# A change to a kernel

A Trainium2 kernel in Tile. Each change is traced through the code before it is run; then its result is given, and at the end why.

## The inputs

From the reference program:

~~~python
D_MODEL = 1024
BATCH = 1
SEQ = 256
DEPTH = 2
GRID_W = 64
CTX_LEN = 256
MIX_HALF = D_MODEL // 2
RET_HEADS = 4
RET_DV = MIX_HALF // RET_HEADS
RET_DK = RET_DV // 2
RET_DECAY_BASE = 5
GLA_HEADS = 4
GLA_DV = MIX_HALF // GLA_HEADS
GLA_DK = GLA_DV // 2
GLA_GATE_RANK = 16
GLA_GATE_TAU = 16.0
SCAN_CHUNK = 64
RET_QK = RET_HEADS * RET_DK
RET_V = RET_HEADS * RET_DV
GLA_QK = GLA_HEADS * GLA_DK
GLA_V = GLA_HEADS * GLA_DV
EVEN_SPLITS = (RET_QK, RET_QK, RET_V, RET_V, GLA_QK, GLA_QK, GLA_V, GLA_V, 2 * GLA_GATE_RANK)
EVEN_PROJ = 2 * RET_QK + 2 * RET_V + 2 * GLA_QK + 2 * GLA_V + 2 * GLA_GATE_RANK
ATT_HEAD_DIM = 64
ATT_Q_HEADS = D_MODEL // ATT_HEAD_DIM
ATT_GROUP = 4
ATT_KV_HEADS = ATT_Q_HEADS // ATT_GROUP
WINDOW = 128
ATT_BLOCK = 128
ATT_QW = ATT_Q_HEADS * ATT_HEAD_DIM
ATT_KVW = ATT_KV_HEADS * ATT_HEAD_DIM
ATT_PROJ = ATT_QW + 2 * ATT_KVW
ROPE_BASE = 10000.0
D_FF = 4 * D_MODEL
DEEPNORM_ALPHA = (2.0 * DEPTH) ** 0.25
LN_EPS = 1e-5
RMS_EPS = 1e-6
def setup_inputs(seed=0):
    out = dict(first_inputs(seed))
    for name, value in second_inputs(seed + 1).items():
        if name != "x":
            out[name + "_2"] = value
    return out
def setup_inputs(seed=0):
    import zlib
    import numpy as np
    out = dict(_drawn_inputs(seed))
    spreads = {}
    factors = {'ev_gla_gk_b': 8.0,
     'ev_gla_norm_g': 8.0,
     'od_sink': 8.0,
     'norm1_g_2': 4.004,
     'norm2_g_2': 7.382,
     'lb_logits_2': 7.178,
     'rec_out_g_2': 8.0,
     'q_norm_g_2': 8.0,
     'k_norm_g_2': 8.0,
     'idx_k_norm_g_2': 6.263,
     'idx_k_norm_b_2': 7.14,
     'attn_out_g_2': 8.0,
     'b_rg_2': 8.0,
     'b_re_2': 28.753}
    for name, (base, spread) in spreads.items():
        noise = np.random.default_rng([zlib.crc32(name.encode()), seed]).standard_normal(out[name].shape)
        drawn = base * np.exp(spread * noise) if base else spread * noise
        out[name] = __import__('jax').numpy.asarray(drawn.astype(out[name].dtype))
    for name, factor in factors.items():
        out[name] = (out[name] * factor).astype(out[name].dtype)
    return out
~~~

## The kernel

This version passes the check below. Parts that the changes do not touch are left out, as marked.

~~~python
import math
from contextlib import ExitStack
import numpy as np
import concourse.bass as bass
import concourse.tile as tile
from concourse import mybir
F32 = mybir.dt.float32
F32R = mybir.dt.float32r
BF = mybir.dt.bfloat16
I32 = mybir.dt.int32
AF = mybir.ActivationFunctionType
OP = mybir.AluOpType
# ... lines 13 to 18 left out
def shape_constants():
# ... lines 20 to 53 left out
    for h in (64, 32, 16, 8, 4, 2, 1):
        base = (i // (2 * h)) * 2 * h
        last = base + h - 1
        second = i > last
        a = i[:, None]
        m_ = np.where(second[None, :], (a > last[None, :]) & (a <= i[None, :]), (a > i[None, :]) & (a <= last[None, :]))
        lev.append(m_)
        msk.append((base[:, None] == base[None, :]) & ~second[:, None] & second[None, :])
    msk.append(np.eye(128))
# ... lines 63 to 80 left out
COFF = {}
# ... lines 82 to 88 left out
def emit(tc, I, out, taps=None, stop=None):
# ... lines 90 to 95 left out
    pe, ve, ac, po, sy = nc.tensor, nc.vector, nc.scalar, nc.gpsimd, nc.sync
    cp = st.enter_context(tc.tile_pool(name="const", bufs=1))
# ... lines 98 to 106 left out
    def pst(tag, shape=(128, 512)):
        return psum["pool"].tile(list(shape), F32, name=nm(tag + "_"), tag=tag, bufs=psum["tags"][tag])
# ... lines 109 to 120 left out
    def mt(tag, shape=(128, 512), dt=F32):
        return misc["pool"].tile(list(shape), dt, name=nm(tag + "_"), tag=tag, bufs=misc["tags"][tag])
# ... lines 123 to 135 left out
    def mmps(shape=(128, 512)):
        return pst("g", shape)
    def xps(shape=(128, 512)):
        return pst("x", shape)
# ... lines 140 to 165 left out
    def rsqrt(o, i, eps, scale=None):
        if scale is None:
            ve.tensor_scalar(o, i, eps, None, op0=OP.add)
        else:
            ve.tensor_scalar(o, i, scale, eps, op0=OP.mult, op1=OP.add)
# ... lines 171 to 204 left out
    class Opnd:
        def __init__(self, ntok, nk=8):
# ... lines 207 to 209 left out
            self.hi = [h4() for _ in range(g)]
            self.lo = [h4() for _ in range(g)]
# ... lines 212 to 217 left out
            g, j = divmod(k, self.per)
            return self._v(self.hi[g])[:, j:j + nk, c0:c1], self._v(self.lo[g])[:, j:j + nk, c0:c1]
        def __getitem__(self, k):
            return self.pair(k)
    def kview(w2d, k0, nk, c0, ncol):
        return w2d[k0 * 128:(k0 + nk) * 128, c0:c0 + ncol].rearrange("(k p) f -> p k f", p=128)
    def c128(c):
        return slice(c * 128, (c + 1) * 128)
    def mm3(ps, ah, al, bh, bl, start, stop):
        pe.matmul(ps, ah, bh, start=start, stop=False)
        pe.matmul(ps, ah, bl, start=False, stop=False)
        pe.matmul(ps, al, bh, start=False, stop=stop)
    def gemm_f(w2d, c0, ncol, aT, ntok, evac, pairs=False):
        nm_ = ncol // 128
        ps = [mmps((128, ntok)) for _ in range(nm_)]
        for half in range(2):
            w = wsplit(wload(kview(w2d, half * 4, 4, c0, ncol)), pairs)
            for m in range(nm_):
                ms = slice(m * 128, (m + 1) * 128)
                for k in range(4):
                    ah, al = aT[half * 4 + k]
                    mm3(ps[m], w[k][0][:, ms], w[k][1][:, ms], ah[:, :ntok], al[:, :ntok],
                        half == 0 and k == 0, half == 1 and k == 3)
                if half == 1:
                    evac(m, ps[m])
    def mm_t(ps, aT, tsl, k, w, start, stop, cs=slice(None)):
        ah, al = aT[k]
        pe.matmul(ps, ah[:, tsl], w[0][:, cs], start=start, stop=False)
        pe.matmul(ps, ah[:, tsl], w[1][:, cs], start=False, stop=False)
        pe.matmul(ps, al[:, tsl], w[0][:, cs], start=False, stop=stop)
    def gemm_t(w2d, c0, ncol, aT, toks, evac):
        ps = {t: mmps((128, ncol)) for t in toks}
        for half in range(2):
            w = wsplit(wload(kview(w2d, half * 4, 4, c0, ncol)))
            for t in toks:
                for k in range(4):
                    mm_t(ps[t], aT, c128(t), half * 4 + k, w[k], half == 0 and k == 0, half == 1 and k == 3)
                if half == 1:
                    evac(t, ps[t])
    crow = t1()[:24, :128]
    ac.dma_start(crow[0:8], I["c"].rearrange("b (k p) -> (b k) p", p=128))
    ac.dma_start(crow[8:16], I["c_ctx"].rearrange("(k p) -> k p", p=128))
    ac.dma_start(crow[16:24], I["c_2"].rearrange("b (k p) -> (b k) p", p=128))
    csil = t1()[:24, :128]
    act(csil, crow, AF.Silu)
    cps = xps((128, 24))
    pe.transpose(cps, csil, ident[:24, :24])
    cT1 = cp.tile([128, 8, 32], F32, name="cT1")
    cT2 = cp.tile([128, 8, 32], F32, name="cT2")
    po.memset(cT1, 0.0)
    po.memset(cT2, 0.0)
    ve.tensor_copy(cT1[:, :, 0], cps[:, 0:8])
    ve.tensor_copy(cT1[:, :, 1], cps[:, 8:16])
    ve.tensor_copy(cT2[:, :, 0], cps[:, 16:24])
    brA = cp.tile([96, 128], F32, name="brA")
    brB = cp.tile([48, 128], F32, name="brB")
    ac.dma_start(brA, I["b_mod"].rearrange("i (j p) -> (i j) p", p=128))
    ac.dma_start(brB, I["b_ada_2"].rearrange("i (j p) -> (i j) p", p=128))
# ... lines 276 to 285 stand in the diff
                      skip_group_check=True, tile_position=(0, 32 * a))
        for half in range(2):
            v = wload(kview(w2d, half * 4, 4, blk * 512, 512))
            for k in range(4):
                for a in range(4):
                    pe.matmul(ps[32 * a:32 * a + 32, :], cT[:, half * 4 + k, :], v[:, k, c128(a)], start=False,
                              stop=half == 1 and k == 3, skip_group_check=True, tile_position=(0, 32 * a))
# ... lines 293 to 311 stand in the diff
    for s, nme in enumerate(("x", "ctx")):
        for a in range(2):
            t_ = t4()
            ac.dma_start(t_, I[nme][0, a * 128:(a + 1) * 128, :])
            xin.append(t_)
    def affine_split(ps, dst, k, nk, c0, n, sc, bi):
        h = t2()
        hv = h[:, :nk * n].rearrange("p (a b) -> p a b", a=nk)
        for j in range(nk):
            act(hv[:, j], ps[:, j], AF.Identity, scale=sc[:, k + j:k + j + 1], bias=bi[:, k + j:k + j + 1])
        hi, lo = dst.span(k, nk, c0, c0 + n)
        split(hv, hi, lo, heng=ve)
    def transpose_in(srcs, dst, c0, sc, bi, ks=range(0, 8, 2)):
        for k in ks:
            ps = xps((128, 2, 256))
            for j in range(2):
                for a in range(2):
                    pe.transpose(ps[:, j, a * 128:(a + 1) * 128], srcs[a][:, (k + j) * 128:(k + j + 1) * 128], ident)
            affine_split(ps, dst, k, 2, c0, 256, sc, bi)
    W = I["ev_w_in"][0]
    TOK = (0, 1, 2, 3)
    vb = {}
    s1 = cp.tile([128, 2, 8], F32, name="s1_0")
    hT = Opnd(512)
    vps = {t: mmps() for t in TOK}
    for half in range(2):
        mods(0, half)
        mods(0, 2 + half)
        for r in (1, 0):
            ve.tensor_scalar_add(s1[:, r, 4 * half:4 * half + 4], cfm[0][:, r, 8 + 4 * half:12 + 4 * half], 1.0)
            transpose_in(xin[2 * r:2 * r + 2], hT, 256 * r, s1[:, r], vec(0, 0, r), ks=(4 * half, 4 * half + 2))
        w = wsplit(wload(kview(W, half * 4, 4, 2048, 512)))
        for t in TOK:
            for k in range(4):
                mm_t(vps[t], hT, c128(t), half * 4 + k, w[k], half == 0 and k == 0, half == 1 and k == 3)
    for t in TOK:
        if t % 2 == 0:
            big = t4()
        vb[t] = big[:, (t % 2) * 512:(t % 2) * 512 + 512]
        act(vb[t], vps[t], AF.Copy)
    if stop == "h":
        st.close()
        return
    cload_into(t4(), ["gla_f", "gla_b", "below"])
    th = cp.tile([128, 8], F32, name="th")
    ac.dma_start(th, bass.AP(tensor=I["ev_ret_theta"].tensor, offset=I["ev_ret_theta"].offset, ap=[[0, 128], [1, 8]]))
    lg = cp.tile([128, 8], F32, name="lg")
    ex, u, mk, num = sm((128, 8)), sm((128, 8)), sm((128, 8)), sm((128, 8))
    act(ex, th, AF.Exp)
    act(u, ex, AF.Identity, scale=-1.0, bias=one)
    act(lg, u, AF.Ln)
    ve.tensor_scalar(mk, u, 1.0, None, op0=OP.is_equal)
    ve.tensor_sub(num, lg, mk)
    ve.tensor_mul(num, num, ex)
    ve.tensor_scalar(u, u, -1.0, None, op0=OP.add)
    ve.tensor_sub(u, u, mk)
    ve.reciprocal(u, u)
    ve.scalar_tensor_tensor(lg, num, -1.0, u, op0=OP.mult, op1=OP.mult)
# ... lines 370 to 392 left out
    def ev_gate(i):
        def f(t, ps):
            g = e2()
            act(g, ps, AF.Tanh, scale=0.5)
            ve.scalar_tensor_tensor(g, g, 1.0, ps, op0=OP.add, op1=OP.mult)
# ... lines 398 to 400 left out
    def rms_head(o_ps):
# ... lines 402 to 406 left out
        ve.tensor_reduce(ss, sq.rearrange("p (a b) -> p a b", a=4), axis=AX.X, op=OP.add)
        rsqrt(ss, ss, 4e-6, 4.0 / 128)
        return o, ss
    def gate_head(o, ss, gi, gcol, grow, kchunk):
# ... lines 411 to 419 left out
        ps = xps()
# ... lines 421 to 425 left out
    def av_ps(A_x, A_c, v, head):
        o = xps((128, 4, 128))
        hs = slice(head * 128, (head + 1) * 128)
        for t in range(4):
            terms = []
            if t < 2:
                for sb in range(2):
                    terms.append((A_x[:, sb, t * 128:(t + 1) * 128], v[sb][:, hs]))
            for sb in range(2):
                terms.append((A_c[sb][:, t * 128:(t + 1) * 128], v[2 + sb][:, hs]))
# ... lines 436 to 445 left out
    ps = xps()
# ... lines 447 to 455 left out
    for t in range(4):
        zp = xps()
# ... lines 458 to 461 left out
        ve.tensor_scalar(mn, zp, 0.0, None, op0=OP.min)
        ve.scalar_tensor_tensor(nab, mn, 2.0, zp, op0=OP.mult, op1=OP.subtract)
# ... lines 464 to 466 left out
        la.append(mn)
    gemm_f(W, 1536, 512, hT, 512, ev_f(qb, kb, 0.125, 1.0))
    mods_rows(0, 4)
    mods_rows(0, 5)
# ... lines 471 to 474 left out
    for blk in range(2):
        q, k = qb[blk], kb[blk]
        V = []
        for d in range(2):
# ... lines 479 to 484 left out
            for c in (2, 3, 0, 1):
                ps = xps()
                pe.matmul(ps[:, :384], la[c][:, d * 256 + blk * 128:d * 256 + blk * 128 + 128], G, start=True, stop=True)
# ... lines 488 to 502 left out
            V.append((qI, kI, qL, kL, qX, kX))
        for hd in range(2):
            head = 2 * blk + hd
            pr = slice(64 * hd, 64 * hd + 64)
            (fqI, fkI, fqL, fkL, fqX, fkX), (bqI, bkI, bqL, bkL, bqX, bkX) = V
            pc = [xps(), xps()]
            px = xps((128, 2, 256))
            pb = xps((128, 4, 128))
# ... lines 511 to 534 left out
            heads.append(rms_head(o))
# ... lines 536 to 538 left out
    for blk in (6, 8):
        mods(0, blk)
    gemm_f(W, 0, 512, hT, 512, ev_f(qa, ka, 1.0, 0.125))
    for blk in (7, 9):
        mods(0, blk)
    gemm_t(W, 512, 512, hT, TOK, ev_t(va))
    mods_rows(0, 10)
    mods_rows(0, 11)
# ... lines 547 to 551 left out
    def ret_decay(head):
# ... lines 553 to 557 left out
        ve.scalar_tensor_tensor(DI, CT["rdm"], lb, DI, op0=OP.mult, op1=OP.add)
# ... lines 559 to 563 left out
    def ret_scores(head):
        blk, hd = divmod(head, 2)
# ... lines 566 to 570 left out
        for sb in range(2):
            pc = xps()
            pe.matmul(pc, ka[blk][pr, 256 + 128 * sb:384 + 128 * sb], qa[blk][pr, :], start=True, stop=True)
            ve.tensor_mul(Ac[sb][:, :256], pc[:, :256], DX[:, sb, :])
            ve.tensor_mul(Ac[sb][:, 256:], pc[:, 256:], DI[:, sb, :])
        px = xps((128, 2, 256))
        for sb in range(2):
            pe.matmul(px[:, sb, :], ka[blk][pr, 128 * sb:128 * sb + 128], qa[blk][pr, :256], start=True, stop=True)
        ve.tensor_mul(Ax, px, DI)
        att[head] = Ax, Ac
    ret_decay(0)
    ret_scores(0)
    ret_decay(1)
    for head in range(4):
        if head < 3:
            ret_scores(head + 1)
        if head < 2:
            ret_decay(head + 2)
        heads.append(rms_head(av_ps(*att[head], va, head)))
    for h_, (o, ss) in enumerate(heads):
        gate_head(o, ss, 0, h_ * 128, None, h_)
    for k in range(8):
        tap(f"yT{k}", yT[k][0].bitcast(F32))
        tap(f"yL{k}", yT[k][1].bitcast(F32))
    prow = t1()[:64, :128]
    ac.dma_start(prow[0:32], I["ln_g"].rearrange("i j (k p) -> (i j k) p", p=128))
    ac.dma_start(prow[32:64], I["ln_b"].rearrange("i j (k p) -> (i j k) p", p=128))
    ps = xps((128, 64))
    pe.transpose(ps, prow, ident[:64, :64])
    pcol = cp.tile([128, 2, 2, 2, 8], F32, name="pcol")
    ve.tensor_copy(pcol.rearrange("p g i j k -> p (g i j k)"), ps)
    def sc_bias(i, j, cs, cb, name, nrow=2):
        s_ = cp.tile([128, nrow, 8], F32, name=name + "s")
        b_ = cp.tile([128, nrow, 8], F32, name=name + "b")
        for r in range(nrow):
            ve.tensor_scalar_add(b_[:, r], cs[r], 1.0)
            ve.tensor_mul(s_[:, r], b_[:, r], pcol[:, 0, i, j])
            ve.tensor_mul(b_[:, r], b_[:, r], pcol[:, 1, i, j])
            ve.tensor_add(b_[:, r], b_[:, r], cb[r])
        return s_, b_
    s2, b2 = sc_bias(0, 0, [vec(0, 4, r) for r in range(2)], [vec(0, 3, r) for r in range(2)], "ln00")
    def brow1024(src_ap, eng=None):
        t_ = t4()
        (eng or po).dma_start(t_, bass.AP(tensor=src_ap.tensor, offset=src_ap.offset, ap=[[0, 128], [1, 1024]]))
        return t_
    def ln_stats(z, bs, hf):
        ve.bn_stats(bs[:, hf], z[:, hf * 512:(hf + 1) * 512])
    def ln_apply(z, bs):
        mv = sm((128, 4))
        ve.bn_aggr(mv[:, 0:2], bs)
        rsqrt(mv[:, 1:2], mv[:, 1:2], 1e-5)
        ve.tensor_scalar(mv[:, 2:3], mv[:, 0:1], mv[:, 1:2], -1.0, op0=OP.mult, op1=OP.mult)
        ve.tensor_scalar(z[:, 0:512], z[:, 0:512], mv[:, 0:1], mv[:, 1:2], op0=OP.subtract, op1=OP.mult)
        act(z[:, 512:1024], z[:, 512:1024], AF.Identity, scale=mv[:, 1:2], bias=mv[:, 2:3])
    def keep_x(z, rows, dst):
        xn = t4()
        po.tensor_tensor(xn, z, rows[0], op=OP.mult)
        po.tensor_tensor(xn, xn, rows[1], op=OP.add)
        po.dma_start(dst, xn)
    def tok_rows(d, t):
        return d[t * 128:(t + 1) * 128, :]
    def resid_half(ps, z, gate, cs, tmp):
# ... lines 633 to 638 stand in the diff
    g1 = [brow1024(mods_dram[0][r, 2048:3072]) for r in range(2)]
    lnr = [brow1024(I["ln_g"][0, 0]), brow1024(I["ln_b"][0, 0])]
    z, bst = {}, {}
    for t in (2, 3, 0, 1):
        z[t] = t4()
        po.dma_start(z[t], I["x" if t < 2 else "ctx"][0, (t % 2) * 128:(t % 2) * 128 + 128, :])
        bst[t] = sm((128, 2, 6))
    h2T = Opnd(512)
    ps = {t: mmps() for t in (2, 3, 0, 1)}
    for half in (1, 0):
        w = wsplit(wload(kview(Wo, half * 4, 4, 0, 512)))
        for t in (2, 3, 0, 1):
            for k in range(4):
                mm_t(ps[t], yT, c128(t), half * 4 + k, w[k], half == 1 and k == 0, half == 0 and k == 3)
    for t in (2, 3, 0, 1):
        resid_half(ps[t], z[t], g1[t // 2], HF[0], e2())
        ln_stats(z[t], bst[t], 0)
    w = {}
    for half in (1, 0):
        for k, x_ in enumerate(wsplit(wload(kview(Wo, half * 4, 4, 512, 512)))):
            w[half * 4 + k] = x_
    for r in (1, 0):
        for t in (2 * r, 2 * r + 1):
            ps = mmps()
            for j, k in enumerate((4, 5, 6, 7, 0, 1, 2, 3)):
                mm_t(ps, yT, c128(t), k, w[k], j == 0, j == 7)
# ... lines 665 to 670 stand in the diff
    for k in range(8):
        tap(f"h2h{k}", h2T[k][0].bitcast(F32))
        tap(f"h2l{k}", h2T[k][1].bitcast(F32))
# ... lines 674 to 688 stand in the diff
        ve.tensor_mul(s, r, r)
        hi, lo = hid[j]
        split(s, hi, lo)
    W1, W2 = I["mlp_w1"][0], I["mlp_w2"][0]
    acc = {}
    def w1_unit(c, u):
        return wsplit(wload(kview(W1, 0, 8, c * 512 + u * 256, 256)))
    def w1_mm(ps, w, m, sl):
        ms = slice(m * 128, (m + 1) * 128)
        for k in range(8):
            ah, al = h2T[k]
            mm3(ps[:, sl], w[k][0][:, ms], w[k][1][:, ms], ah[:, sl], al[:, sl], k == 0, k == 7)
    def w2_mm(w, hid, t):
        ps = mmps()
        for k in range(4):
            mm_t(ps, hid, c128(t), k, w[k], k == 0, k == 3)
        return ps
    hids = [Opnd(512, nk=4)]
    w = [w1_unit(0, u) for u in range(2)]
    ps = [mmps() for _ in range(4)]
    for sl in (slice(256, 512), slice(0, 256)):
        for j in range(4):
            w1_mm(ps[j], w[j // 2], j % 2, sl)
            if sl.start == 0:
                hidden(ps[j], hids[0], j, 512)
    for c in range(1, 9):
        if c < 8:
            hids.append(Opnd(512, nk=4))
        pw = []
        for u in range(2):
            if c < 8:
                w = w1_unit(c, u)
                for m in range(2):
# ... lines 722 to 728 stand in the diff
                continue
            for t in range(4):
                ps = w2_mm(w, hids[c - 1], t)
                if c == 1 and u == 0:
                    acc[t] = t4()
                if c == 1:
# ... lines 735 to 741 stand in the diff
            for t in (2, 3, 0, 1):
                r = t // 2
                for cs in HF:
                    xr = t2()
# ... lines 746 to 753 stand in the diff
    for r in (1, 0):
        for t in (2 * r, 2 * r + 1):
            bs = sm((128, 2, 6))
            for hf in range(2):
                ps = w2_mm(pw[hf], hids[7], t)
                tmp = e2()
                ve.tensor_mul(tmp, ps, g2[r][:, HF[hf]])
# ... lines 761 to 766 stand in the diff
    for k in range(8):
        tap(f"hh{k}", hT[k][0].bitcast(F32))
        tap(f"hl{k}", hT[k][1].bitcast(F32))
    if stop == "l0":
        st.close()
        return
    identb = cp.tile([128, 128], BF, name="identb")
    ve.tensor_copy(identb, ident)
    cload_into(t4(), ["cosk", "sink", "perm", "wm"])
    wmb = cp.tile([128, 2, 128], BF, name="wmb")
    ve.tensor_copy(wmb.rearrange("p a b -> p (a b)"), CT["wm"])
    sinkr = cp.tile([128, 16], F32, name="sinkr")
    po.dma_start(sinkr, bass.AP(tensor=I["od_sink"].tensor, offset=I["od_sink"].offset, ap=[[0, 128], [1, 16]]))
    nsink = cp.tile([128, 16], F32, name="nsink")
    for cb in range(2):
        ve.tensor_scalar(nsink[:, cb * 8:cb * 8 + 8].rearrange("p (m h) -> p m h", h=2),
                         sinkr[:, cb * 8:cb * 8 + 8].rearrange("p (h m) -> p m h", h=2), -1.0, None, op0=OP.mult)
    W = I["od_w_qkv"][0]
    def rope(raw, dst):
        ps = xps((128, 256))
        pe.matmul(ps, CT["perm"], raw, start=True, stop=True)
        tmp = t1()
        ve.tensor_mul(tmp, ps, CT["sink"])
        po.tensor_mul(dst, raw, CT["cosk"])
        ve.tensor_add(dst, dst, tmp)
    kT = t4()
    vT = t4()
    kraw = t4()
    kvw = sum([wsplit(wload(kview(W, half * 4, 4, 1024, 512))) for half in range(2)], [])
    for r in (1, 0):
        kps = [mmps((128, 256)) for _ in range(2)]
        for m in range(2):
            sl = slice(m * 128, (m + 1) * 128)
            for k in range(8):
                ah, al = hT[k]
                h, l = kvw[k]
                mm3(kps[m], h[:, sl], l[:, sl], ah[:, r * 256:r * 256 + 256], al[:, r * 256:r * 256 + 256],
                    k == 0, k == 7)
            if r:
                act(kT[:, m * 512 + 256:m * 512 + 512], kps[m], AF.Copy)
            else:
                act(kraw[:, m * 512:m * 512 + 256], kps[m], AF.Copy)
                rope(kraw[:, m * 512:m * 512 + 256], kT[:, m * 512:m * 512 + 256])
        for t in (2 * r, 2 * r + 1):
            ps = mmps((128, 256))
            sl = slice(t * 128, (t + 1) * 128)
            for k in range(8):
                mm_t(ps, hT, sl, k, kvw[k], k == 0, k == 7, cs=slice(256, 512))
            act(vT[:, t * 256:t * 256 + 256], ps, AF.Copy)
    kTh, kTl = h4(), h4()
    split(kT, kTh, kTl)
    qT = [(h4(), h4()) for _ in range(2)]
    for cb in range(2):
        def ev_q(m, ps, cb=cb):
            raw = t1()
            act(raw, ps, AF.Copy, scale=0.125)
            q = t1()
# ... lines 824 to 830 left out
    T_ = [dict() for _ in pairs]
# ... lines 832 to 871 left out
        cb, tq, m = pairs[i]
        o = T_[i]["o"] = pst("o", (128, 4, 128)) if m == 0 else T_[i - 1]["o"]
        with tc.high_priority(60):
            for c in range(4):
                for hd in range(2):
                    v0 = c * 256 + (2 * cb + hd) * 64
                    pe.matmul(o[64 * hd:64 * hd + 64, m, :], vT[:, v0:v0 + 64], T_[i]["pT"][:, c, hd], start=c == 0,
                              stop=c == 3, skip_group_check=True, tile_position=(0, 64 * hd))
        if m == 3:
            hi, lo = aT.span(cb * 4, 4, tq * 128, tq * 128 + 128)
            act(hi, o, AF.Copy)
            ve.tensor_sub(lo, o, hi.bitcast(F32))
    N_ = len(pairs)
    a_scores(0)
    a_max(0)
    for i in range(N_ + 1):
        if i + 1 < N_:
            a_scores(i + 1)
        if i < N_:
            a_exp(i)
        if i >= 1:
            a_evac(i - 1)
        if i + 1 < N_:
            a_max(i + 1)
        if i >= 1:
            a_av(i - 1)
        if i < N_:
            a_turn(i)
    psum_tags(g=4, x=4)
    tap("aT0", aT.hi[0].bitcast(F32))
    tap("aT1", aT.hi[1].bitcast(F32))
    W = I["od_w_out"][0]
    def od_out(cb, half):
        r = wr.tile([128, 2048], F32, name=nm("wr_"), tag="wr")
        v = r.rearrange("p (k f) -> p k f", k=4)
        for a in range(2):
            sy.dma_start(v[64 * a:64 * a + 64], bass.AP(
                tensor=W.tensor, offset=W.offset + (half * 512 + a * 256) * 1024 + cb * 512,
                ap=[[1024, 64], [64 * 1024, 4], [1, 512]]))
        return v
    g1 = brow1024(mods_dram[1][0, 2048:3072])
    lnr = [brow1024(I["ln_g"][1, 0]), brow1024(I["ln_b"][1, 0])]
    s2, b2 = sc_bias(1, 0, [vec(1, 4, 0)], [vec(1, 3, 0)], "ln10", nrow=1)
    z, bst = {}, {}
    for t in range(2):
        z[t] = t4()
        po.dma_start(z[t], tok_rows(xres1, t))
        bst[t] = sm((128, 2, 6))
    h2T = Opnd(256)
    xres2 = dp.tile([256, 1024], F32, name="xres2")
    for cb in range(2):
        w = sum([wsplit(od_out(cb, half)) for half in range(2)], [])
        for t in range(2):
            ps = mmps()
            for k in range(8):
                mm_t(ps, aT, c128(t), k, w[k], k == 0, k == 7)
            resid_half(ps, z[t], g1, HF[cb], e2())
            ln_stats(z[t], bst[t], cb)
# ... lines 930 to 935 stand in the diff
    W1, W2 = I["mlp_w1"][1], I["mlp_w2"][1]
    accp = {(t, hf): xps() for t in range(2) for hf in range(2)}
    hids = [None] * 8
    for c in range(9):
        pw = []
        for u in range(2):
            if c < 8:
                if u == 0:
                    hids[c] = Opnd(256, nk=4)
                w = w1_unit(c, u)
                for m in range(2):
                    ps = mmps((128, 256))
                    w1_mm(ps, w, m, slice(0, 256))
                    hidden(ps, hids[c], 2 * u + m, 256)
            if c:
                pw.append(wsplit(wload(kview(W2, (c - 1) * 4, 4, u * 512, 512))))
                if c == 8:
                    continue
                for t in range(2):
                    for k in range(4):
                        mm_t(accp[t, u], hids[c - 1], c128(t), k, pw[u][k], c == 1 and k == 0, False)
    for t in range(2):
        for hf in range(2):
            for k in range(4):
                mm_t(accp[t, hf], hids[7], c128(t), k, pw[hf][k], False, k == 3)
    n_row = t1()[:16, :128]
    ac.dma_start(n_row[0:8], I["norm1_g_2"].rearrange("i (k p) -> (i k) p", p=128))
    ac.dma_start(n_row[8:16], I["norm2_g_2"].rearrange("i (k p) -> (i k) p", p=128))
    ps = xps((128, 16))
    pe.transpose(ps, n_row, ident[:16, :16])
    ncol = cp.tile([128, 16], F32, name="ncol")
    ve.tensor_copy(ncol, ps)
    sB1 = cp.tile([128, 8], F32, name="sB1")
    sB2 = cp.tile([128, 8], F32, name="sB2")
    bB1, bB2 = vec(2, 0, 0), vec(2, 3, 0)
    ve.scalar_tensor_tensor(sB1, vec(2, 1, 0), 1.0, ncol[:, 0:8], op0=OP.add, op1=OP.mult)
    ve.scalar_tensor_tensor(sB2, vec(2, 4, 0), 1.0, ncol[:, 8:16], op0=OP.add, op1=OP.mult)
    g2 = brow1024(mods_dram[1][0, 5120:6144])
    lnr = [brow1024(I["ln_g"][1, 1]), brow1024(I["ln_b"][1, 1])]
    x2 = []
    xs = []
    def rms_rows(x, sq_to):
        ss = sm((128, 1))
        act(sq_to, x, AF.Square, accum_out=ss)
        rsqrt(ss, ss, 1e-6, 1.0 / 1024)
        return ss
    for a in range(2):
        xr = t4()
        po.dma_start(xr, xres2[a * 128:(a + 1) * 128, :])
        zz = xr
        bs = sm((128, 2, 6))
        for hf in range(2):
            resid_half(accp[a, hf], zz, g2, HF[hf], e2())
            ln_stats(zz, bs, hf)
        ln_apply(zz, bs)
        po.tensor_mul(zz, zz, lnr[0])
        ve.tensor_add(zz, zz, lnr[1])
        x2.append(zz)
        w_ = t4()
# ... lines 995 to 1000 stand in the diff
    if stop == "l1":
        st.close()
        return
    misc_tags(t2=8, E=2, S=1, ro=2, md=10, t1=5)
    W = I["w_in_2"][0]
    lbr = [t2(), t2()]
    for r in range(2):
        ac.dma_start(lbr[r], bass.AP(tensor=I["lb_logits_2"].tensor, offset=I["lb_logits_2"].offset + r * 512,
                                     ap=[[0, 128], [1, 512]]))
    mxl = t2()
    ve.tensor_tensor(mxl, lbr[0], lbr[1], op=OP.max)
    for r in range(2):
        po.tensor_sub(lbr[r], lbr[r], mxl)
        act(lbr[r], lbr[r], AF.Exp)
    po.tensor_add(mxl, lbr[0], lbr[1])
    ve.reciprocal(mxl, mxl)
    po.tensor_mul(lbr[0], lbr[0], mxl)
    ve.tensor_scalar(lbr[1], lbr[0], -1.0, 1.0, op0=OP.mult, op1=OP.add)
    ft, kkt = [None] * 2, [None] * 2
    kF, qF, vv, iqT = t4(), t4(), t4(), t4()
    aqT, akT, av, rgs = t4(), t4(), t4(), t4()
    later = []
    def ev_rf(t, ps):
        sg = t2()
        act(sg, ps, AF.Sigmoid)
        po.tensor_mul(sg, sg, lbr[1])
        f = t2()
        ve.scalar_tensor_tensor(f, sg, 1.0e-19, lbr[0], op0=OP.max, op1=OP.add)
        ve.tensor_scalar(sg, f, -1.0, 1.0, op0=OP.mult, op1=OP.add)
        ft[t], kkt[t] = f, sg
    def ev_rq(m, ps):
        sg = t1()
        act(sg, ps, AF.Sigmoid)
        ve.tensor_mul(qF[:, m * 256:(m + 1) * 256], ps, sg)
    def ev_rg(t, ps):
        sg = t2()
        act(sg, ps, AF.Sigmoid)
        ve.tensor_mul(rgs[:, t * 512:(t + 1) * 512], ps, sg)
    def ev_to(dst):
        return lambda t, ps: act(dst[:, t * 512:(t + 1) * 512], ps, AF.Copy)
    def ev_iq(m, ps):
        act(iqT[:, m * 256:(m + 1) * 256], ps, AF.Copy, scale=0.125)
    def ev_qk(dst, cc):
        def f(t, ps):
            sq = t2()
            act(sq, ps, AF.Square)
            ss = sm((128, 8))
            ve.tensor_reduce(ss, sq.rearrange("p (h d) -> p h d", h=8), axis=AX.X, op=OP.add)
            rsqrt(ss, ss, 1e-6, 1.0 / 64)
            ve.tensor_tensor(sq.rearrange("p (h d) -> p h d", h=8), ps.rearrange("p (h d) -> p h d", h=8),
                             ss[:, :, None].to_broadcast([128, 8, 64]), op=OP.mult)
            def turn():
                p2 = xps((128, 4, 128))
                for m in range(4):
                    pe.transpose(p2[:, m], sq[:, m * 128:(m + 1) * 128], ident)
                act(dst.rearrange("p (m n) -> p m n", m=4)[:, :, t * 128:(t + 1) * 128], p2, AF.Copy,
                    scale=colp[:, cc:cc + 1])
            later.append(turn)
        return f
    PROJ = [("t", 512, ev_rf), ("f", 0, ev_rq), ("t", 1536, ev_rg), ("t", 1024, ev_to(vv)),
            ("f", 3584, ev_iq), ("t", 2048, ev_qk(aqT, 0)), ("t", 2560, ev_qk(akT, 1)), ("t", 3072, ev_to(av))]
    pw, pp = {}, {}
    def p_split(n):
        if n < 2 * len(PROJ):
            g, half = divmod(n, 2)
            kind, c0, _ = PROJ[g]
            src = kview(W, half * 4, 4, c0, 512) if kind == "t" else kview(W, 0, 8, c0 + half * 256, 256)
            pw[n] = wsplit(wload(src), lengs=(ve, po))
    def p_step(n):
# ... lines 1070 to 1072 left out
        w = pw.pop(n)
        if kind == "t":
            if half == 0:
                pp[g] = [mmps() for _ in range(2)]
# ... lines 1077 to 1081 left out
        else:
            for m in range(2):
                ps = mmps((128, 256))
# ... lines 1085 to 1109 left out
    ps = xps((128, 8))
# ... lines 1111 to 1120 left out
    ps = xps((72, 256))
# ... lines 1122 to 1128 left out
    for t in range(2):
        ps = xps((128, 72))
# ... lines 1131 to 1133 left out
        iws.append(iw)
# ... lines 1135 to 1141 left out
        def turn(t=t, n_=n_):
            ps2 = xps((128, 128))
            pe.transpose(ps2, n_, ident)
            act(ikT[:, t * 128:(t + 1) * 128], ps2, AF.Identity, scale=colp[:, 2:3], bias=colp[:, 3:4])
        later.append(turn)
    p_step(3)
    for t in range(2):
        ps = xps((128, 4, 128))
# ... lines 1150 to 1155 left out
    for t in range(2):
# ... lines 1157 to 1159 left out
        lft.append((hi, lo))
# ... lines 1161 to 1169 left out
    ps = xps((8, 384))
# ... lines 1171 to 1176 left out
    O = [mt("ro") for _ in range(2)]
    U = [dict() for _ in range(8)]
# ... lines 1179 to 1193 left out
    def h_scores(u):
        h, t = divmod(u, 2)
        D = U[u]
        ps = pst("s", (128, 8, 128))
# ... lines 1198 to 1203 left out
        ve.tensor_reduce(D["A"], Sm.rearrange("p l n -> p n l"), axis=AX.X, op=OP.add)
        if t == 1:
            px = xps((128, 128))
# ... lines 1207 to 1209 left out
    def h_out(u):
        h, t = divmod(u, 2)
        D = U[u]
        o = xps((128, 128))
# ... lines 1214 to 1221 left out
    def scores(tq):
# ... lines 1223 to 1227 left out
        for gi, grp in enumerate(groups):
            ps = xps((128, per, nk))
# ... lines 1230 to 1235 left out
            for j, hh in enumerate(grp):
                first = admt[:, 0:128] if tq == 0 else admt[:, 128:384]
                ve.scalar_tensor_tensor(sc, r[:, j], iws[tq][:, hh:hh + 1], first if gi == 0 and j == 0 else sc,
                                        op0=OP.mult, op1=OP.add)
# ... lines 1240 to 1280 left out
        ps = pst("t", (128, 4, 128))
# ... lines 1282 to 1288 left out
    def rec_out(t):
# ... lines 1290 to 1292 left out
        ve.tensor_reduce(ss, sq.rearrange("p (a b) -> p a b", a=4), axis=AX.X, op=OP.add)
# ... lines 1294 to 1299 left out
    T_ = [dict() for _ in pairs]
    den = {tq: sm((128, 8)) for tq in range(2)}
    oo = {}
    def d_scores(i):
# ... lines 1304 to 1306 left out
        for hd in range(2):
            s_ = pst("s", (128, nk))
            T_[i]["s"].append(s_)
# ... lines 1310 to 1345 left out
    def att_out(tq):
# ... lines 1347 to 1355 left out
        ve.tensor_reduce(ss, sq, axis=AX.X, op=OP.add)
# ... lines 1357 to 1364 left out
    def o_mm(half, t, cb):
        if half == 0:
            ops[t, cb] = mmps()
# ... lines 1368 to 1377 left out
    def router_in():
        po.memset(ones, 1.0)
        ve.tensor_tensor(wgs, wg, sB2[:, :, None].to_broadcast([128, 8, 20]), op=OP.mult)
        ps = pst("s", (128, 20))
# ... lines 1382 to 1402 left out
            router_in()
        if i in (1, 2):
            ow_split(0, i - 1)
        if i in (4, 5, 6):
            o_mm(0, 1 - (i - 4) // 2, i % 2)
        if i == 5:
            att_out(1)
        if i in (5, 6):
            ow_split(1, i - 5)
    x3 = x2
    def x3_add(t, cb):
        cs = HF[cb]
        tmp = t2()
        ve.tensor_mul(tmp, ops[t, cb], g1[:, cs])
        ve.tensor_add(x3[t][:, cs], x3[t][:, cs], tmp)
    att_out(0)
    for t in (1, 0):
        for cb in range(2):
            if (t, cb) not in ops:
                o_mm(0, t, cb)
            o_mm(1, t, cb)
            x3_add(t, cb)
    tap("x3", x3[0])
    if stop == "mix":
        st.close()
        return
    def logits_in(t):
        ss = sm((128, 4))
        w_ = t4()
        for hf in range(2):
            act(w_[:, HF[hf]], x3[t][:, HF[hf]], AF.Square, accum_out=ss[:, hf:hf + 1])
        ve.tensor_tensor(ss[:, 2:3], ss[:, 0:1], ss[:, 1:2], op=OP.add)
        rsqrt(ss[:, 2:3], ss[:, 2:3], 1e-6, 1.0 / 1024)
        ve.tensor_scalar(w_[:, HF[0]], x3[t][:, HF[0]], ss[:, 2:3], None, op0=OP.mult)
        act(w_[:, HF[1]], x3[t][:, HF[1]], AF.Copy, scale=ss[:, 2:3])
        for g in range(2):
            ps = pst("s", (128, 4, 128))
            for j in range(4):
                pe.transpose(ps[:, j], w_[:, c128(4 * g + j)], ident)
            if g:
                ve.tensor_copy(hmT[:, 4 * g:4 * g + 4, c128(t)], ps)
            else:
                act(hmT[:, 4 * g:4 * g + 4, c128(t)], ps, AF.Copy)
        lps[t] = pst("t" if t else "o", (128, 20))
        for k in range(8):
            pe.matmul(lps[t], hmT[:, k, c128(t)], wgs[:, k], start=k == 0, stop=k == 7)
        hi, lo = h4(), h4()
        split(w_, hi, lo)
        po.dma_start(xs_dram[t * 128:(t + 1) * 128, :], w_)
        return hi, lo
    hmT_ = [t4() for _ in range(2)]
    class HmT:
        def __getitem__(self, ix):
            p, k, c = ix
            if isinstance(k, slice):
                return hmT_[k.start // 4].rearrange("p (k n) -> p k n", k=4)[p, :, c]
            return hmT_[k // 4].rearrange("p (k n) -> p k n", k=4)[p, k % 4, c]
# ... lines 1460 to 1465 stand in the diff
    R_ = t2(F32, (128, 400))
    off = 0
    def rv(*shape):
        nonlocal off
        n = int(np.prod(shape))
        v = R_[:, off:off + n]
        off += n
        if len(shape) == 2:
            v = v.rearrange("p (a b) -> p a b", a=shape[0])
        elif len(shape) == 3:
            v = v.rearrange("p (a b c) -> p a b c", a=shape[0], b=shape[1])
        return v
    tie = CT["tie"][:, 0:8].rearrange("p (a b) -> p a b", a=2)
    lgt = rv(2, 20)
    for t in (1, 0):
        ve.tensor_tensor(lgt[:, t], lps[t], brt, op=OP.add)
    gm, g_oh, tm2 = rv(2, 1), rv(2, 4), rv(2, 1)
    def first_max(src, oh, mx):
        ve.tensor_reduce(mx, src, axis=AX.X, op=OP.max)
        ve.tensor_tensor(oh, src, mx.to_broadcast([128, 2, 4]), op=OP.is_equal)
        ve.tensor_tensor(oh, oh, tie, op=OP.mult)
        ve.tensor_reduce(tm2, oh, axis=AX.X, op=OP.max)
        ve.tensor_tensor(oh, oh, tm2.to_broadcast([128, 2, 4]), op=OP.is_equal)
    gl = lgt[:, :, 0:4]
    first_max(gl, g_oh, gm)
    psum_tags(g=4, x=4)
    ps = xps((128, 3, 4))
    pe.matmul(ps[:, 0], CT["lt"], g_oh[:, 0], start=True, stop=True, skip_group_check=True)
    pe.matmul(ps[:, 1], CT["lt"], g_oh[:, 1], start=True, stop=False, skip_group_check=True)
    pe.matmul(ps[:, 1], ones, g_oh[:, 0], start=False, stop=True, skip_group_check=True)
    pe.matmul(ps[:, 2], ones, g_oh[:, 0], start=True, stop=False, skip_group_check=True)
    pe.matmul(ps[:, 2], ones, g_oh[:, 1], start=False, stop=True, skip_group_check=True)
    rk4, rank = rv(2, 4), rv(2, 1)
    ve.tensor_tensor(rk4, ps[:, 0:2], g_oh, op=OP.mult)
    ve.tensor_reduce(rank, rk4, axis=AX.X, op=OP.add)
    Gr = h4()
    Gv = Gr.rearrange("p (t g s) -> p t g s", t=2, g=4)
    for g in range(4):
        for t in range(2):
            ve.tensor_scalar(Gv[:, t, g], CT["slot"], rank[:, t], g_oh[:, t, g:g + 1], op0=OP.is_equal, op1=OP.mult)
    xg = Opnd(512)
    def gather(k):
        ps = xps()
        for part in range(2):
            for t in range(2):
                pe.matmul(ps, xhl[t][part][:, c128(k)], Gr[:, HF[t]], start=part == 0 and t == 0, stop=part == 1 and t == 1)
        a = t2()
        act(a, ps, AF.Identity, scale=sB2[:, k:k + 1], bias=bB2[:, k:k + 1])
        split(a, *xg[k], heng=None if k % 2 else ve)
    for k in range(2):
        gather(k)
    eg, gate = rv(2, 4), rv(2, 1)
    ve.tensor_tensor(eg, gl, gm.to_broadcast([128, 2, 4]), op=OP.subtract)
    act(eg, eg, AF.Exp)
    ve.tensor_reduce(gate, eg, axis=AX.X, op=OP.add)
    em, ein = rv(2, 4, 4), rv(2, 4)
    ve.tensor_tensor(em, lgt[:, :, 4:20].rearrange("p t (g e) -> p t e g", g=4),
                     g_oh[:, :, None, :].to_broadcast([128, 2, 4, 4]), op=OP.mult)
    ve.tensor_reduce(ein, em, axis=AX.X, op=OP.add)
    oh1, oh2, m1, m2, en2 = rv(2, 4), rv(2, 4), rv(2, 1), rv(2, 1), rv(2, 4)
    first_max(ein, oh1, m1)
    ve.scalar_tensor_tensor(en2, oh1, -3.0e38, ein, op0=OP.mult, op1=OP.add)
    first_max(en2, oh2, m2)
    ew, w1_, w2_, comb = rv(2, 1), rv(2, 1), rv(2, 1), rv(2, 4)
    ve.tensor_tensor(ew, m2, m1, op=OP.subtract)
    act(ew, ew, AF.Exp)
    ve.scalar_tensor_tensor(w1_, ew, 1.0, gate, op0=OP.add, op1=OP.mult)
    ve.reciprocal(w1_, w1_)
    ve.tensor_tensor(w2_, w1_, ew, op=OP.mult)
    ve.tensor_tensor(comb, oh1, w1_.to_broadcast([128, 2, 4]), op=OP.mult)
    ve.tensor_tensor(oh2, oh2, w2_.to_broadcast([128, 2, 4]), op=OP.mult)
    ve.tensor_tensor(comb, comb, oh2, op=OP.add)
# ... lines 1538 to 1543 left out
    ve.tensor_scalar(ovm[:, 1:2], ovm[:, 0:1], -1.0, 4.0, op0=OP.mult, op1=OP.add)
# ... lines 1545 to 1548 left out
    ps = xps((128, 4, 4))
# ... lines 1550 to 1554 left out
    def scatter_in():
        for t in range(2):
            ps = xps((128, 4, 128))
# ... lines 1558 to 1562 left out
    def experts(steps, last):
        yp = [None, None]
        def w_part(Wd, xop, sl):
            p = mmps()
# ... lines 1567 to 1571 left out
        def turn(he):
            ps = xps((128, 4, 128))
# ... lines 1574 to 1580 left out
        def down(step, hh, hl_, end):
            wsrc, _, _, _, gts, e = step
            if e == 0:
                yp[:] = [xps(), xps()]
# ... lines 1585 to 1601 left out
            for hf in range(2):
                for t in range(2):
                    ps = xps()
# ... lines 1605 to 1607 left out
                    if end:
                        last(t, HF[hf])
        prev = None
        for step in steps:
            wsrc, xop, sl, cb, _, e = step
# ... lines 1613 to 1630 left out
    with tc.If(ovn > 0):
        rk2 = sm((128, 2))
        ve.tensor_scalar(rk2, rank.rearrange("p a b -> p (a b)"), -128.0, None, op0=OP.add)
        sl_ = t1()[:, :128]
        o_, _ = COFF["slot"]
# ... lines 1636 to 1642 left out
        ps = xps((128, 256))
# ... lines 1644 to 1647 left out
        ps = xps((128, 4))
# ... lines 1649 to 1653 left out
        for t in range(2):
# ... lines 1655 to 1658 left out
            parts.append((hi, lo))
        for k in range(8):
            ps = xps((128, 128))
# ... lines 1662 to 1666 left out
            act(a, ps, AF.Identity, scale=sB2[:, k:k + 1], bias=bB2[:, k:k + 1])
# ... lines 1668 to 1679 left out
    data = dict(inputs)
# ... lines 1681 to 1690 left out
~~~

## The check

Each version is built for the chip and then run in the instruction-level simulator with its race detector on. The run must end, and the outputs must be finite and agree with the reference within bounds. A version can fail by a data race, a semaphore race, a deadlock, NaN or inf, wrong values, a read of memory that it has not written, or a refusal by the build. The simulator fills memory that was never written with NaN and refuses most reads of bytes that still belong to an earlier tile. Tile gives a tile its slot at its first write; tiles of one tag take their slots in the order in which the code first writes them, while other ready work may be reordered; a deadlock over slots is found when the kernel is built. The race detector takes semaphore waits and drains, with what follows from them, as order. Queue order serves between TensorE's matmuls and transposes, except in the row-tile case below; on another engine it does not order a compute instruction's write after an earlier compute instruction's read, whatever the distance. It also counts as data races, when nothing orders them, two engines on one PSUM bank and 32-partition quadrant, reads included; two matmuls from different row tiles of one tiling mode into one bank and quadrant; and two Pool instructions in which different Q7 cores both read or both write the same 16 partitions, the cores being counted from each operand's start partition. A wait on an engine's compute instruction covers its earlier compute instructions. Most reads of SBUF or PSUM bytes last written under another tensor's name are refused, padding included.

## Change 1, to the kernel above

~~~diff
--- before.py
+++ after.py
@@ -276,10 +276,10 @@
     MOD = [(I["w_mod"][0], cT1, brA, 0, 2), (I["w_mod"][1], cT1, brA, 48, 2), (I["w_ada_2"][0], cT2, brB, 0, 1)]
     cfm = [cp.tile([128, n, 48], F32, name=f"cfm{i}") for i, (_, _, _, _, n) in enumerate(MOD)]
     mods_dram = [dp.tile([n, 6144], F32, name=f"mods{i}") for i, n in enumerate((2, 1, 1))]
-    def mods_ev(i, blk):
+    def mods_ev(i, blk, ps_of=xps):
         w2d, cT, br, j0, _ = MOD[i]
         nb = br.shape[0]
-        ps = xps((128, 128))
+        ps = ps_of((128, 128))
         for a in range(4):
             j = j0 + blk * 4 + a
             pe.matmul(ps[32 * a:32 * a + 32, :], ident[:nb, j:j + 1].to_broadcast([nb, 32]), br, start=True, stop=False,
@@ -293,19 +293,18 @@
         ev = md()
         act(ev, ps, AF.Copy)
         return ev
-    def mods_col(i, blk, ev):
-        p2 = xps((128, 128))
+    def mods_col(i, blk, ev, ps_of=xps):
+        p2 = ps_of((128, 128))
         pe.transpose(p2, ev, ident)
         n = MOD[i][4]
         ve.tensor_copy(cfm[i][:, :, blk * 4:blk * 4 + 4], p2.rearrange("p (a r) -> p r a", r=32)[:, :n])
     def mods(i, blk):
         mods_col(i, blk, mods_ev(i, blk))
-    def mods_rows(i, blk, col=False):
-        ev = mods_ev(i, blk)
-        if col:
-            mods_col(i, blk, ev)
+    def rows_out(i, blk, ev):
         for r in range(2 if i == 0 else 1):
             po.dma_start(mods_dram[i][r, blk * 512:(blk + 1) * 512].rearrange("(a f) -> a f", a=4), ev[r:r + 97:32, :])
+    def mods_rows(i, blk):
+        rows_out(i, blk, mods_ev(i, blk))
     def vec(i, v, r):
         return cfm[i][:, r, v * 8:v * 8 + 8]
     xin = []
@@ -633,6 +632,22 @@
         ve.tensor_mul(tmp, ps, gate[:, cs])
         ve.scalar_tensor_tensor(z[:, cs], z[:, cs], ALPHA, tmp, op0=OP.mult, op1=OP.add)
     HF = (slice(0, 512), slice(512, 1024))
+    NF = (3, (1, 1.5, 2, 3, 4, 5, 6, 7), 1, 2, 2)
+    fills = [(1, 0), (1, 2), (1, 1), (1, 3), (1, 4), (1, 5), (1, 6), (1, 8), (1, 7), (1, 9), (2, 0), (2, 2), (2, 1), (2, 3),
+             (2, 4), (1, 10), (1, 11), (2, 5), (2, 6), (2, 8), (2, 7), (2, 9), (2, 10), (2, 11)]
+    turns = []
+    def fill(n=1, ps_of=mmps, last=False):
+        for _ in range(n):
+            i, b = fills.pop(0)
+            ev = mods_ev(i, b, ps_of)
+            if turns:
+                mods_col(*turns.pop(), ps_of)
+            if b in (4, 5, 10, 11):
+                rows_out(i, b, ev)
+            else:
+                turns.append((i, b, ev))
+        if last and turns:
+            mods_col(*turns.pop(), ps_of)
     xcres = dp.tile([256, 1024], F32, name="xcres")
     xres = dp.tile([256, 1024], F32, name="xres")
     Wo = I["ev_w_out"][0]
@@ -665,6 +680,8 @@
             resid_half(ps, z[t], g1[r], HF[1], e2())
             ln_stats(z[t], bst[t], 1)
             ln_apply(z[t], bst[t])
+        if r == 0:
+            fill(NF[0])
         transpose_in([z[2 * r], z[2 * r + 1]], h2T, 256 * r, s2[:, r], b2[:, r])
         for a in range(2):
             keep_x(z[2 * r + a], lnr, tok_rows(xcres if r else xres, a))
@@ -674,15 +691,6 @@
     if stop == "l0a":
         st.close()
         return
-    fills = [lambda b=b: mods(1, b) for b in (0, 2, 1, 3, 6, 8, 7, 9)]
-    fills += [lambda b=b: mods_rows(1, b) for b in (4, 5, 10, 11)]
-    fills += [lambda b=b: mods(2, b) for b in (0, 2, 1, 3)]
-    fills += [lambda b=b: mods_rows(2, b) for b in (4, 5)]
-    fills += [lambda b=b: mods_rows(2, b, True) for b in (6, 8, 7, 9)]
-    fills += [lambda b=b: mods_rows(2, b) for b in (10, 11)]
-    def fill():
-        if fills:
-            fills.pop(0)()
     def hidden(ps, hid, j, n):
         r, s = e2()[:, :n], e2()[:, :n]
         act(r, ps, AF.Relu)
@@ -722,7 +730,8 @@
                     ps = mmps()
                     w1_mm(ps, w, m, slice(0, 512))
                     hidden(ps, hids[c], 2 * u + m, 512)
-                fill()
+                if c in NF[1]:
+                    fill()
             w = wsplit(wload(kview(W2, (c - 1) * 4, 4, u * 512, 512)))
             if c == 8:
                 pw.append(w)
@@ -735,7 +744,6 @@
                     act(acc[t][:, HF[u]], ps, AF.Copy)
                 else:
                     ve.tensor_add(acc[t][:, HF[u]], ps, acc[t][:, HF[u]])
-            fill()
         if c == 7:
             lnr = [brow1024(I["ln_g"][0, 1]), brow1024(I["ln_b"][0, 1])]
             g2 = [brow1024(mods_dram[0][r, 5120:6144]) for r in range(2)]
@@ -746,8 +754,6 @@
                     po.dma_start(xr, tok_rows(xcres if r else xres, t % 2)[:, cs])
                     po.tensor_tensor(acc[t][:, cs], acc[t][:, cs], g2[r][:, cs], op=OP.mult)
                     ve.scalar_tensor_tensor(acc[t][:, cs], xr, ALPHA, acc[t][:, cs], op0=OP.mult, op1=OP.add)
-    while fills:
-        fill()
     s1_1, b1_1 = sc_bias(0, 1, [vec(1, 1, r) for r in range(2)], [vec(1, 0, r) for r in range(2)], "ln01")
     xres1 = dp.tile([256, 1024], F32, name="xres1")
     hT = Opnd(512)
@@ -761,6 +767,8 @@
                 ve.tensor_add(acc[t][:, HF[hf]], acc[t][:, HF[hf]], tmp)
                 ln_stats(acc[t], bs, hf)
             ln_apply(acc[t], bs)
+        if r == 0:
+            fill(NF[2], last=True)
         transpose_in([acc[2 * r], acc[2 * r + 1]], hT, 256 * r, s1_1[:, r], b1_1[:, r])
     for a in range(2):
         keep_x(acc[a], lnr, tok_rows(xres1, a))
@@ -930,6 +938,7 @@
             if cb == 1:
                 tap(f"z1_{t}", z[t])
                 ln_apply(z[t], bst[t])
+    fill(NF[3])
     transpose_in([z[0], z[1]], h2T, 0, s2[:, 0], b2[:, 0])
     for a in range(2):
         keep_x(z[a], lnr, tok_rows(xres2, a))
@@ -995,6 +1004,7 @@
         ss = rms_rows(zz, w_)
         ve.tensor_scalar(w_, zz, ss, None, op0=OP.mult)
         xs.append(w_)
+    fill(len(fills) - NF[4], last=True)
     tap("x2", x2[0])
     hB = Opnd(256)
     transpose_in(xs, hB, 0, sB1, bB1)
@@ -1460,6 +1470,7 @@
     hmT = HmT()
     xs_dram = dp.tile([256, 1024], F32, name="xs_dram")
     xhl, lps = [None, None], [None, None]
+    fill(NF[4], last=True)
     for t in (1, 0):
         xhl[t] = logits_in(t)
     misc_tags(t2=9, t1=6)
~~~

### Trace

1. Hunks in order.
   - `mods_ev`, `mods_col`: the PSUM source becomes `ps_of` (default `xps`, tag "x").
   - `rows_out` is split out of `mods_rows`. It sends `ev` to `mods_dram`.
   - A list `fills` of 24 pairs, a list `turns`, and `fill(n, ps_of=mmps, last)` are added. They touch tags "g" and `md`, `cfm[i]` and `mods_dram`.
   - `fill(NF[0])` is added in the layer-0 out-projection for r == 0.
   - The old lambda list and old `fill` go.
   - In the first MLP one `fill()` per u stays under `c in NF[1]`. The second `fill()` and the `while fills` drain go.
   - `fill(NF[2], last=True)` stands before the r == 0 transposes.
   - `fill(NF[3])` stands before the layer-1 `h2T` transposes.
   - `fill(len(fills) - NF[4], last=True)` stands after the `x2`/`xs` loop, and `fill(NF[4], last=True)` before `logits_in`.

2. PSUM operand legality. `mmps((128, 128))` is an F32 tile of tag "g", as `xps` is of "x". The four matmul groups write partitions 32a to 32a+31 at `tile_position=(0, 32 * a)`: four column tiles, one row tile. The Trainium skill's PSUM page says different quadrants of a bank are independent for `first_mm` clears, so each `start=True` clears only its own quadrant. Moving the tile to tag "g" changes nothing in that. The transpose `p2` is a separate tile. Closed.

3. Is tag "g" alive at each call? `mmps` is used beside the first four places: `ps = mmps()` in the out-projection, the MLP, `w2_mm` and the layer-1 projection. At `fill(len(fills) - NF[4])` the tags are still those of `psum_tags(g=4, x=4)`. At `fill(NF[4])`, `o_mm` has just used `mmps`. Could slots be held? The MLP tiles of "g" are each evacuated by `hidden` or the `acc` add before more are asked for, and `fill` holds none across calls. `accp` holds four "x" tiles, but no `fill` falls inside that loop. Closed on the printed lines.

4. `md` slots. `ev = mods_ev(...)` is first written before `mods_col(*turns.pop(), ps_of)` reads the previous one, so two `md` tiles live together. One bank of `md` would cycle. The early count of `md` is in left-out lines; the later one is `md=10`. No verdict can rest on this.

5. Trip counts of `fills`, numbered from 0.
   - `fill(NF[0])` runs once (r == 0) with n = 3: pairs 0 to 2, which are (1,0), (1,2), (1,1). Columns for 0 and 2 are written, and (1,1) is pending.
   - MLP: c = 1 to 7 are in `NF[1]`, the value 1.5 matches no c, and u takes two values, giving 14 calls. First trip c=1, u=0: pair 3, (1,3), and column (1,1) is written. Middle trip c=4, u=0 is the seventh call: pair 9, (1,9), with column (1,7) written. Last trip c=7, u=1: pair 16, (1,11).
   - `fill(NF[2], last=True)`: pair 17, (2,5).
   - `fill(NF[3])`, n = 2: pairs 18 and 19, (2,6) and (2,8). Column (2,6) is written during the second, and (2,8) stays in `turns`.
   - Four remain. `len(fills) - NF[4]` = 2: pairs 20 and 21, (2,7) and (2,9).
   - `fill(NF[4])`: pairs 22 and 23, (2,10) and (2,11). The list is then empty.

6. Readers in layer 0 to 1. `sc_bias(0, 1, ...)` after the first MLP reads `vec(1, 1, r)` and `vec(1, 0, r)`, that is blocks 2, 3, 0, 1. Column (1,3) was written by the call for pair 4, long before. `g1 = brow1024(mods_dram[1][0, 2048:3072])` reads blocks 4 and 5, stored by pairs 4 and 5. `sc_bias(1, 0, ...)` reads `vec(1, 4, 0)` and `vec(1, 3, 0)`, blocks 8, 9, 6, 7. Column (1,9) was written with pair 10. `g2 = brow1024(mods_dram[1][0, 5120:6144])` reads blocks 10 and 11, pairs 15 and 16. All are written first.

7. Readers of block set 2, in code order after the layer-1 MLP:
   `ve.scalar_tensor_tensor(sB1, vec(2, 1, 0), ...)` reads `cfm[2][:, 0, 8:16]`, blocks 2 and 3. Column (2,3) was written at pair 14's call. Good.
   `ve.scalar_tensor_tensor(sB2, vec(2, 4, 0), 1.0, ncol[:, 8:16], ...)` reads `cfm[2][:, 0, 32:40]`. Who writes those? `mods_col` with blk 8 writes 32:36, and with blk 9 writes 36:40.

8. Has either run by then? After `fill(NF[3])`, (2,8) is only in `turns`, with no `last=True`, and no `fill` call stands between that point and the `sB2` line. Its column is written by the pop inside pair 20's call, in `fill(len(fills) - NF[4], last=True)`, after the `for a in range(2)` loop and so later in the code. (2,9) is not even computed until pair 21. In the old code `while fills` drained everything before layer 1. So all eight columns 32:40 are unwritten when `sB2` reads them.

9. Could scheduling rescue it? Tile records dependencies in trace order: the later copies into `cfm[2][:, :, 32:40]` are writes after this read and wait on it. `cfm[2]` is a bufs=1 const tile with its own storage, and no earlier writer of those columns is printed. The read meets unwritten bytes on any schedule.

10. `bB2 = vec(2, 3, 0)` is only a view. Its instruction reads come in `gather`, after (2,6) and (2,7) are copied. `bB1` reads blocks 0 and 1, written earlier. Neither fails.

11. Remaining rows: `mods_dram[2]` blocks 4 and 5 are stored by pairs 14 and 17, before the last part's lines. Blocks 10 and 11 are stored by pairs 22 and 23 before `logits_in`. Readers of these are in left-out lines.

12. Weighing. The certain fault is the `sB2` computation reading `cfm[2]` columns 32 to 39 before any write. The columns hold the NaN fill, and `sB2` feeds `wgs` and `gather`. The first event is the unwritten read itself. The `md` slot question depends on a left-out count and ranks below. The forecast is failure on a read of never-written memory, with NaN as the nearest alternative label.

Verdict before the run: it reads memory that it has not written, or goes out of bounds (chance of passing: 3 in 100).

### Result

The version read memory that it had not written, or went out of bounds.

~~~text
RuntimeError: Attempt to read data for sbuf tensor cfm2_110 (id: 19) accessed memory that's uninitialized
~~~

## Trying a fix

Steps 7 and 8 found this fault: `cfm2_110` is `cfm[2]`, whose columns 32:40 `sB2` reads before pairs 20 and 21 have filled them. A repair must place the read after `fill(len(fills) - NF[4], last=True)`; moving the read keeps the change's schedule of fills.

~~~diff
--- before.py
+++ after.py
@@ -979,5 +979,4 @@
     bB1, bB2 = vec(2, 0, 0), vec(2, 3, 0)
     ve.scalar_tensor_tensor(sB1, vec(2, 1, 0), 1.0, ncol[:, 0:8], op0=OP.add, op1=OP.mult)
-    ve.scalar_tensor_tensor(sB2, vec(2, 4, 0), 1.0, ncol[:, 8:16], op0=OP.add, op1=OP.mult)
     g2 = brow1024(mods_dram[1][0, 5120:6144])
     lnr = [brow1024(I["ln_g"][1, 1]), brow1024(I["ln_b"][1, 1])]
@@ -1006,4 +1005,5 @@
         xs.append(w_)
     fill(len(fills) - NF[4], last=True)
+    ve.scalar_tensor_tensor(sB2, vec(2, 4, 0), 1.0, ncol[:, 8:16], op0=OP.add, op1=OP.mult)
     tap("x2", x2[0])
     hB = Opnd(256)
~~~

Pair 20's call writes columns 32:36, and the final pop of that `fill` writes 36:40, so the moved read meets written data. The printed users of `sB2`, in `router_in` and `gather`, come later, and `ncol` and `sB2` are const tiles, so no slot count changes. The risk left is a hidden second fault: a left-out reader of `mods_dram[2]` blocks 10 and 11 ahead of `fill(NF[4], last=True)`. That seems unlikely. Chance of passing: 88 in 100.

The patched version passed the check.

The run confirms that moving the line ends the unwritten read; the patched version was not run on a chip. The patch cures the fault and gives up only the earlier place of the `sB2` computation. The cause's "before pairs 20 and 21 have filled them" is false for pair 20: columns 32:36 belong to pair 19, popped in pair 20's call. "A repair must place the read after" is too strict: raising `NF[3]` to 4 and passing `last=True` there would write the columns ahead of the line's first place, which was not tried. The try also leaves out a third printed user of `sB2`, the `act` in the `tc.If(ovn > 0)` block; it comes later too.

## Why change 1 failed

The deciding rule is in the check text and the message: most reads of SBUF never written are refused, the `sB2` line's among them. Before the change `while fills:` emptied the list ahead of layer 1, so the `sB2` line found its columns written. A chip would be harmed too (not run). By the code, `sB2` would be built once from stale SBUF bytes and would then scale `wgs` and the gathered tokens.

The trace in hindsight. The forecast was right, and by the real cause. Steps 7 and 8 decided it. The pair counts in step 5 hold on recount: 3, 14, 1, 2, 2 and 2 make 24.

Step 3 is false in "each evacuated by `hidden` or the `acc` add before more are asked for". In the first MLP's opening part the line `ps = [mmps() for _ in range(4)]` asks for four before any is evacuated. From c = 1 on, where `fill` is called, each tile is evacuated before the next is asked for, though at c = 1 the `w2_mm` tiles are evacuated by `act(acc[t][:, HF[u]], ps, AF.Copy)` and not by the add.

Step 4 is false in "One bank of `md`". `md` is listed in `misc_tags`, beside the SBUF tags, and what it takes is a slot. "Would cycle" is unsupported too: the transpose that reads the earlier `ev` does not depend on the later one, so it is ready work that may be scheduled ahead of the later `ev`'s first write.

Step 10 names only `gather` for the reads of `bB2`; the `act` in the `tc.If(ovn > 0)` block reads it as well, also after the copies.

Step 4 also rested on the left-out early `md` count, and step 11 on left-out readers. The patched version keeps `turns` and passes, so the result settles the slot doubt.

To carry over. When precomputation is spread out as deferred work popped from a list, number the items at each call. For every reader check that the item's final write, including one held back by a call, precedes it in the code.
